# A change to a kernel

A Trainium2 kernel in raw Bass. Each change is traced through the code before it is run; then its result is given, and at the end why.

## The inputs

From the reference program:

~~~python
D_MODEL = 1024
BATCH = 1
SEQ = 512
DEPTH = 2
DEC_BATCH = 1
DEC_SEQ = 32
PAST_LEN = 512
CHUNK = 64
Q_BLOCK = 128
HEAD_DIM = 64
FOX_HEADS = 8
DIFF_HEADS = 4
RWKV_HEADS = 8
FOX_W = FOX_HEADS * HEAD_DIM
DIFF_W = DIFF_HEADS * 2 * HEAD_DIM
RWKV_W = RWKV_HEADS * HEAD_DIM
BRANCH_W = 512
N_BRANCH = 3
DECAY_LORA = 64
AAA_LORA = 64
GATE_LORA = 128
RWKV_IN = 3 * RWKV_W + DECAY_LORA + AAA_LORA + GATE_LORA
ROT_DIM = HEAD_DIM // 4
ROPE_THETA = 500000.0
N_MEM = 256
XATTN_HEADS = 4
XATTN_HEAD_DIM = 128
XATTN_W = XATTN_HEADS * XATTN_HEAD_DIM
FFN_HIDDEN = -(-8 * D_MODEL // (3 * 256)) * 256
IN_SPLITS = (FOX_W, FOX_W, FOX_W, FOX_HEADS, DIFF_W, DIFF_W, DIFF_W, RWKV_IN, N_BRANCH * D_MODEL)
IN_WIDTH = sum(IN_SPLITS)
RWKV_SPLITS = (RWKV_W, RWKV_W, RWKV_W, DECAY_LORA, AAA_LORA, GATE_LORA)
FORGET_BIAS_MEAN = 2.0
RMS_EPS = 1e-6
RWKV_GN_EPS = 64e-5
kernel_name = 'hybrid_fox_diff_rwkv7_stream_step'
~~~

The reference program's inputs, by name, type and shape:

~~~text
x_prompt: float32 [1, 512, 1024]
x_sample: float32 [1, 32, 1024]
mem_prompt: float32 [1, 256, 1024]
cache_fox_k: float32 [2, 1, 512, 8, 64]
cache_fox_v: float32 [2, 1, 512, 8, 64]
cache_fox_logf: float32 [2, 1, 512, 8]
cache_diff_k: float32 [2, 1, 512, 4, 2, 64]
cache_diff_v: float32 [2, 1, 512, 4, 128]
state_rwkv: float32 [2, 1, 8, 64, 64]
state_rwkv_shift: float32 [2, 1, 1792]
cache_mem_k: float32 [2, 1, 256, 4, 128]
cache_mem_v: float32 [2, 1, 256, 4, 128]
norm_mix_pre: float32 [2, 1024]
norm_mix_post: float32 [2, 1024]
w_in: float32 [2, 1024, 7944]
fox_forget_bias: float32 [2, 8]
diff_lambda: float32 [2, 4, 64]
diff_subln: float32 [2, 128]
rwkv_mu: float32 [2, 1792]
rwkv_w0: float32 [2, 512]
rwkv_w2: float32 [2, 64, 512]
rwkv_a0: float32 [2, 512]
rwkv_a2: float32 [2, 64, 512]
rwkv_g2: float32 [2, 128, 512]
rwkv_kk_scale: float32 [2, 512]
rwkv_ka: float32 [2, 512]
rwkv_rk: float32 [2, 8, 64]
rwkv_ln_gain: float32 [2, 512]
rwkv_ln_bias: float32 [2, 512]
w_branch: float32 [2, 3, 512, 1024]
w_out: float32 [2, 1024, 1024]
norm_x_pre: float32 [2, 1024]
norm_x_post: float32 [2, 1024]
norm_mem: float32 [2, 1024]
w_xq: float32 [2, 1024, 512]
w_xkv: float32 [2, 1024, 1024]
w_xo: float32 [2, 512, 1024]
norm_ffn_pre: float32 [2, 1024]
norm_ffn_post: float32 [2, 1024]
w_ffn_in: float32 [2, 1024, 5632]
w_ffn_out: float32 [2, 2816, 1024]
~~~

## The kernel

This version passes the check below. Parts that the changes do not touch are left out, as marked.

~~~python
from contextlib import ExitStack
import math
import numpy as np
import concourse.bass as bass
from concourse import mybir
F32 = mybir.dt.float32
BF16 = mybir.dt.bfloat16
F32R = mybir.dt.float32r
ACT = mybir.ActivationFunctionType
ALU = mybir.AluOpType
AX = mybir.AxisListType
ds = bass.ds
D_MODEL, SEQ, DEPTH, DEC_SEQ, PAST = 1024, 512, 2, 32, 512
# ... lines 14 to 19 left out
P = 128
T = SEQ + DEC_SEQ
HT = T // 2
KM = D_MODEL // P
TP = 9 * CHUNK
KF = FFN // P
# ... lines 26 to 60 left out
for _name, _w in (("ident", 128), ("stack", 192), ("bdones", 128), ("rot", 128), ("mfox", 128), ("mdiff", 128),
# ... lines 62 to 68 left out
for _name, _w in (("norm_mix_pre", 8), ("norm_mix_post", 8), ("norm_x_pre", 8), ("norm_x_post", 8), ("norm_mem", 8),
                  ("norm_ffn_pre", 8), ("norm_ffn_post", 8), ("rwkv_mu", 14), ("rwkv_w0", 4), ("rwkv_a0", 4),
                  ("rwkv_kk_scale", 4), ("rwkv_ka", 4), ("rwkv_rk", 4), ("rwkv_ln_gain", 4), ("rwkv_ln_bias", 4),
                  ("diff_subln", 1), ("state_rwkv_shift", 14)):
    _v[_name], NVEC_OF[_name] = _n, _w
# ... lines 74 to 79 stand in the diff
    c = np.zeros((P, NCONST), np.float32)
    def put(name, a):
        c[:, _c[name][0]:_c[name][1]] = a
    i64 = np.eye(64, dtype=np.float32)
    put("ident", np.eye(P))
    put("stack", np.tile(np.vstack([i64, i64]), (1, 3)))
    put("bdones", np.kron(np.eye(2), np.ones((64, 64))))
# ... lines 87 to 91 left out
    put("rot", rot)
    q, k = np.arange(P)[:, None], np.arange(P)[None, :]
    put("mfox", np.where(k <= q, 0.0, -1e30))
# ... lines 95 to 97 left out
    for name, m in (("up_d", -1.0 * ((r < s) & same)), ("up_s", r < s), ("up_i", r <= s),
                    ("lo_d", -1.0 * ((r > s) & same)), ("lo_o", (r > s) & ~same)):
        put(name, np.tile(np.vstack([m, m]), (1, 3)))
# ... lines 101 to 113 left out
def build_program(nc, A, C_const, C_rope, O):
# ... lines 115 to 119 left out
    with ExitStack() as ctx:
# ... lines 121 to 126 left out
        def sem(name):
            return ctx.enter_context(nc.semaphore(name))
# ... lines 129 to 133 left out
        brT, brTR = twins("brT", [P, 12, T])
# ... lines 135 to 148 left out
        PS = ctx.enter_context(nc.psum_tensor("PS", [P, 8, 512], F32))
# ... lines 150 to 153 left out
        def bank_on(b):
            return PS[:, b:min(b + 2, 8), :].rearrange("p a n -> p (a n)")
        def diff_scores(p, c):
            return pair(c) if DIFF_TILES[p] == 4 else PS[:, 2 * (p % 2) + c, :]
        def pair(q):
# ... lines 159 to 171 left out
        cv = carver(0)
# ... lines 173 to 175 left out
        cv = carver(FOX_BUF)
# ... lines 177 to 183 left out
        ONES = cv(SEQ)
        PAST_IN = FOX_BUF + 5 * T + 3 * (T + PAST) + 40 + 2 * T + SEQ
        HH = carver(NU - KM * T)(KM, T, of=UR)
        cv = carver(0)
        FQ, FK, FVR, FPK, FVT, FKT = ([], [], [], [], [], [])
        for _ in range(2):
            FQ.append(cv(2, T))
            FK.append(cv(2, T + PAST))
            FVR.append(cv(2, T))
            FPK.append(cv(2, 4, HEAD_DIM))
            FVT.append(cv(2, 9, HEAD_DIM))
# ... lines 195 to 201 stand in the diff
        DTMP, DST = cv(T), cv(3, 8)
        DQ, DK, DVR, DPK, DVT, DKT = ([], [], [], [], [], [])
        for h in range(2):
            if h == 1:
                cv = carver(FOX_BUF)
            DQ.append(cv(T))
            DK.append(cv(T + PAST))
            DVR.append(cv(T))
            DPK.append(cv(4, P))
            DVT.append(cv(9, P))
            DKT.append(cv(5, P))
        cv = carver(max(PAST_IN, 2 * FOX_BUF))
# ... lines 214 to 216 left out
        cv = carver(0)
# ... lines 218 to 221 left out
        LO = cv(12, T)
        cv = carver(0)
# ... lines 224 to 242 left out
        cv = carver(KM * T + T)
        YT, YL = cv(KM, T), carver(KM * T + T)(KM, T, of=UR)
# ... lines 245 to 251 left out
        cv = carver(KM * T + T)
# ... lines 253 to 258 left out
        XST = cv(3, 4)
        cv = carver(0)
# ... lines 261 to 264 left out
        cv = carver(KM * T + T)
        otok = cv(5, D_MODEL)
        ident_loaded, consts_loaded, x_loaded, x_put_act, setup_pe, consts_ready = (
            sem(n) for n in ("ident_loaded", "consts_loaded", "x_loaded", "x_put_act", "setup_pe", "consts_ready"))
        mem_loaded, mem_step, mem_turned, mem_ready = (sem("mem_" + n) for n in ("loaded", "step", "turned", "ready"))
        sq_added, far_half = sem("sq_added"), sem("far_half")
        slot_loaded = [sem(f"slot_loaded{i}") for i in range(RING)]
        split_done, part_used, x_split = sem("split_done"), sem("part_used"), sem("x_split")
        tile_done, tile_freed_act, tile_freed_dve = sem("tile_done"), sem("tile_freed_act"), sem("tile_freed_dve")
        bar = sem("phase_ended")
        vec_loaded, vec_turned, vec_ready = sem("vec_loaded"), sem("vec_turned"), sem("vec_ready")
        sq_act, sq_dve, sums_done, rstd_ready, h_ready = (
            sem(n) for n in ("sq_act", "sq_dve", "sums_done", "rstd_ready", "h_ready"))
        est_stored, est_free = [sem(f"est_stored{i}") for i in range(4)], sem("est_free")
        fx_free, df_free = ([sem(f"{n}_free{h}") for h in range(2)] for n in ("fx", "df"))
        rw_free = sem("rw_free")
        xs_free = sem("xs_free")
        rw_gate_loaded = sem("rw_gate_loaded")
        lf_step, lf_turned, lf_put, lf_stored, dc_ready = (
            sem(n) for n in ("lf_step", "lf_turned", "lf_put", "lf_stored", "dc_ready"))
# ... lines 285 to 292 stand in the diff
        (df_rot, df_rotated, df_scores, df_max, df_exp, df_comb, df_turned, df_put, df_out, df_sq, df_sum, df_rs,
         df_evac) = (sem("df_" + n) for n in ("rot", "rotated", "scores", "max", "exp", "comb", "turned", "put",
                                             "out", "sq", "sum", "rs", "evac"))
        lo_loaded, lo_mixed, lo_act, lo_done, lo_evac_act, lo_evac_dve, lo_stored = (
            sem("lo_" + n) for n in ("loaded", "mixed", "act", "done", "evac_act", "evac_dve", "stored"))
        (rw_loaded, rw_in, rw_sum, rw_clip, rw_exps, rw_chain, rw_state, rw_final, rw_fin, rw_stored) = (
            sem("rw_" + n) for n in ("loaded", "in", "sum", "clip", "exps", "chain", "state", "final", "fin",
                                     "stored"))
        rp_y, rp_mean, rp_yc, rp_sq, rp_var, rp_rs, rp_done = (
            sem("rp_" + n) for n in ("y", "mean", "yc", "sq", "var", "rs", "done"))
        rw_mm, rw_ev, rw_eva = ([sem(f"rw_{n}{g}") for g in range(3)] for n in ("mm", "ev", "eva"))
        xa_loaded, xa_stored, xa_scores, xa_max, xa_exp, xa_norm, xa_turned, xa_put, xa_out, xa_evac = (
            sem("xa_" + n) for n in ("loaded", "stored", "scores", "max", "exp", "norm", "turned", "put", "out",
                                     "evac"))
        end_turned, end_put, end_stored, end_put2 = (
            sem("end_" + n) for n in ("turned", "put", "stored", "put2"))
        fx_rows, shift_stored, lo_w_loaded = (
            sem(n) for n in ("fx_rows", "shift_stored", "lo_w_loaded"))
        lam_step, x_updated = sem("lam_step"), sem("x_updated")
        y_ready, g_ready = sem("y_ready"), sem("g_ready")
        gt_done, gt_evac, gt_cast, gt_free = sem("gt_done"), sem("gt_evac"), sem("gt_cast"), sem("gt_free")
        gt_stored = [sem("gt_stored0"), sem("gt_stored1")]
        gs_loaded, gs_ready, gs_free = [sem(f"gs_loaded{i}") for i in range(4)], sem("gs_ready"), sem("gs_free")
        late_done, late_evac, late_free = sem("late_done"), sem("late_evac"), sem("late_free")
        late_stored = [sem(f"late_stored{i}") for i in range(4)]
        settled = sem("settled")
        NBAR = 5
        def settle(eng):
            eng.sem_inc(settled, 1)
# ... lines 322 to 332 left out
        def _(sp):
            sp.dma_start(const("ident"), C_const[:, 0:P]).then_inc(ident_loaded, 16)
# ... lines 335 to 342 left out
            with sp.Fori(0, DEPTH) as l:
# ... lines 344 to 359 left out
                def branch_loads():
                    def fox_loads(it):
# ... lines 362 to 370 left out
                        for h in range(2):
# ... lines 372 to 382 left out
                            load(FVT[b][:, h, 5:9, :], hd("cache_fox_v")).then_inc(s, 16)
# ... lines 384 to 428 left out
                    for i in range(2):
                        r = R_RW + 1536 + P * i
                        load(LX[:, i, 1:SEQ + 1], proj_d[r:r + P, 0:SEQ]).then_inc(lo_loaded, 16)
# ... lines 432 to 442 left out
                    for p in range(RWKV_HEADS // 2):
                        sp.wait_ge(rw_free, l * 4 + p + 1)
                        for i in (1, 0, 2):
                            r = p * P + R_RW + 512 * i
                            load(W_RAW[:, i, 1:SEQ + 1], proj_d[r:r + P, 0:SEQ]).then_inc(rw_loaded, 16)
                            load(W_RAW[:, i, SEQ + 2:T + 2], proj_d[r:r + P, SEQ:T]).then_inc(rw_loaded, 16)
# ... lines 449 to 501 left out
            for b in range(5):
                sp.wait_ge(*((end_put, 5 + b // 2 + 1) if b % 2 == 0 else (end_put2, b // 2 + 1)))
                to = y_prompt[0, b * P:(b + 1) * P, 512:] if b < 4 else y_sample[0, :, 512:]
                sp.dma_start(to, otok[0:P if b < 4 else DEC_SEQ, b, 512:]).then_inc(far_half, 16)
            sp.wait_ge(far_half, 6 * 16)
        @block.tensor
        def _(pe):
            mm, tr = pe.matmul, pe.transpose
            ident = const("ident")
            pe.wait_ge(ident_loaded, 16)
            def setup():
                for a in range(KM):
# ... lines 514 to 521 left out
                    tr(PS[:, q + 1, 2 * P:2 * P + DEC_SEQ], xtok[0:DEC_SEQ, 4, a * P:(a + 1) * P],
                       ident[0:DEC_SEQ, 0:DEC_SEQ]).then_inc(setup_pe, 1)
# ... lines 524 to 558 left out
            def dense_split(l, g, q, v, rhs, first=True, last=True, it=0, per=0, per_v=None, need=None, exact=False,
                            rot=4, ready=None):
                pe.wait_ge(split_done, l * SPLITS + v + 2 + it * (per if per_v is None else per_v))
# ... lines 562 to 576 left out
                ins.then_inc(tile_done if last else part_used, 1)
# ... lines 578 to 594 left out
            with pe.Fori(0, DEPTH) as l:
# ... lines 596 to 598 left out
                tr(PS[:, 4, 0:NVEC], VR[0:NVEC, :], ident[0:NVEC, 0:NVEC]).then_inc(vec_turned, 1)
# ... lines 600 to 604 left out
                for v in range(2, N_IN):
# ... lines 606 to 612 left out
                    if v == FORGET_AT + 3:
# ... lines 614 to 617 left out
                        tr(PS[0:DEC_SEQ, 7, 32:40], AF[0:8, SEQ:T], ident[0:8, 0:8]).then_inc(lf_turned, 1)
                def late(s):
# ... lines 620 to 625 left out
                    for k in range(k0, k0 + 4):
                        xhi, xlo = of_h_split(k)
                        whi, wlo = (w[:, v % 2, k, :] for w in (WHI, WLO))
                        for i, (w, x) in enumerate(((whi, xhi), (whi, xlo), (wlo, xhi))):
                            ins = mm(PS[:, 7, 0:HT], w, half(x, h), start=(k == 0 and i == 0), stop=(k == 7 and i == 2))
# ... lines 631 to 633 left out
                late(0)
                pe.wait_ge(tile_freed_act, l * TILES + G_IN + N_IN + 4)
                pe.wait_ge(tile_freed_dve, l * TILES + G_IN + N_IN + 4)
# ... lines 637 to 662 stand in the diff
                    def fox_scores(k):
# ... lines 664 to 670 stand in the diff
                        if i < 4:
                            n = (i + 1) * P
                            q = FQ[it % 2][0:66, h, i * P:(i + 1) * P]
# ... lines 674 to 680 stand in the diff
                            ins = mm(PS[0:32, b + 1, 0:32], identb[0:32, 0:32], mfoxb[0:32, 0:32], start=False,
                                     stop=True)
# ... lines 683 to 690 stand in the diff
                        else:
                            for t in range(5):
                                w = P if t < 4 else DEC_SEQ
# ... lines 694 to 731 stand in the diff
                for it in range(DIFF_HEADS // 2):
                    g = pe.snap(l * 2 + it)
                    for h in range(2):
# ... lines 735 to 740 stand in the diff
                                pe.wait_ge(df_rs, g * 2 + h)
                                settle(pe)
                            if i == 1:
                                pe.wait_ge(df_evac, g * 2 + h + 1)
                                settle(pe)
                            for s in range(2):
                                ins = mm(PS[:, 2 * i + s, 0:HT], const("rot"), half(src, s), start=True,
                                         stop=True)
                            ins.then_inc(df_rot, 1)
                            if i == 0 and (it, h) != (0, 0):
# ... lines 751 to 757 stand in the diff
                        ins.then_inc(df_turned, 1)
                        for t in range(4):
                            ins = tr(PS[:, 5, t * P:(t + 1) * P], DPK[h][:, t, :], ident)
# ... lines 761 to 766 left out
                        for t in range(4):
                            ins = tr(PS[:, 4, t * P:(t + 1) * P], DK[h][:, t * P:(t + 1) * P], ident)
                        ins.then_inc(df_turned, 1)
                        pe.wait_ge(df_put, g * 18 + 9 * h + 2)
                        tr(PS[0:32, 5, 0:P], DVR[h][:, SEQ:T], ident)
                        tr(PS[0:32, 5, P:2 * P], DK[h][:, SEQ:T], ident).then_inc(df_turned, 1)
# ... lines 773 to 775 left out
                        def scores(p):
# ... lines 777 to 1115 left out
                for n in range(N_FFO):
                    k0 = 0
                    for part, kn in enumerate(FFO_SPLIT):
                        dense_split(l, G_FFO + n, n % 3, V_FFO + 3 * n + part,
                                    lambda k, k0=k0: (GH[:, k0 + k, :], GL[:, k0 + k, :]), first=(part == 0),
                                    last=(part == 2), rot=3, ready=(g_ready, l * KF + k0) if n == 0 else None)
# ... lines 1122 to 1124 left out
            for c in range(2):
                pe.wait_ge(x_updated, DEPTH * 24 + 4 * c + 4)
                for b in range(5):
# ... lines 1128 to 1131 left out
                    for a in range(4):
                        ins = tr(PS[0:w, j % 8, a * P:(a + 1) * P], xT[:, 4 * c + a, b * P:b * P + w], ident)
                    ins.then_inc(end_turned, 1)
        @block.scalar
        def _(act):
            def f(out, in_, func, **kw):
                return act.activation(out, in_, func, **kw)
            def copy(out, in_):
                return act.copy(out, in_)
            def exps_and_logs():
                act.preload_act_table_set("natural_log_exp_and_others")
            def sigmoids_and_tanhs():
                act.preload_act_table_set("sigmoid_and_others")
            exps_and_logs()
# ... lines 1146 to 1152 stand in the diff
            act.drain()
            def norm_square(l, k, a):
                act.wait_ge(x_updated, l * 24 + 4 * k + a + 1)
                f(SQ[:, a, :], xT[:, a, :], ACT.Square).then_inc(sq_act, 1)
            def norm_rstd(l, k):
                act.wait_ge(sums_done, l * 6 + k + 1)
                for h in range(2):
                    f(half(RS, h), PS[:, SUM_OF[k] + h, 0:HT], ACT.Ln, scale=1.0 / D_MODEL, bias=eps[:, 0:1])
                act.drain()
                f(RS, RS, ACT.Exp, scale=-0.5)
# ... lines 1163 to 1171 left out
            with act.Fori(0, DEPTH) as l:
# ... lines 1173 to 1183 left out
                for v, j in enumerate(IN_ORDER):
# ... lines 1185 to 1198 left out
                    if v == FORGET_AT + 4:
                        act.wait_ge(lf_turned, 2 * l + 2)
                        copy(LFT[:, 0:4, :].rearrange("p a b -> p (a b)"), PS[:, 7, 0:32])
                        copy(LFT[0:DEC_SEQ, 4, :], PS[0:DEC_SEQ, 7, 32:40])
                        act.drain().then_inc(lf_put, 1)
                def late_put(q):
                    act.wait_ge(late_free, l * 2 * N_LATE + q + 1)
                    act.wait_ge(late_done, l * 2 * N_LATE + q + 1)
# ... lines 1207 to 1236 stand in the diff
                            copy(FPT[:, k % 2, 0:P], b[:, 0:P])
                            copy(FPT[0:32, k % 2, P:P + 32], b[0:32, P:P + 32])
                            act.drain().then_inc(fx_put, 1)
                    for k in range(12):
                        if k == 0:
                            fox_prologue(0)
                        if k == 4:
                            fox_prologue(1)
                        if k < 10:
# ... lines 1246 to 1253 stand in the diff
                        act.wait_ge(df_turned, g * 18 + 9 * h + 1)
                        copy(DVT[h][:, 0:4, :].rearrange("p a b -> p (a b)"), PS[:, 4, :]).then_inc(df_put, 1)
# ... lines 1256 to 1266 left out
                        for k in range(7):
                            if k < 5:
                                i = DIFF_TILES[k]
                                m, n = (P, (i + 1) * P) if i < 4 else (DEC_SEQ, T)
                                for c in range(2):
                                    act.wait_ge(df_max, g * 20 + 10 * h + 2 * k + c + 1)
                                    f(DPB[0:m, k % 3, c, 0:n], diff_scores(k, c)[0:m, 0:n], ACT.Exp,
                                      bias=DST[0:m, k % 3, c:c + 1], accum_out=DST[0:m, k % 3, 2 + c:3 + c])
# ... lines 1275 to 1319 left out
                for p in range(4):
                    for i in range(3):
                        j = 3 * p + i
                        act.wait_ge(lo_done, l * 12 + j + 1)
                        for s in range(2):
                            src, to = PS[:, 2 * (j % 3) + s, 0:HT], half(LO[:, 4 * i + p, :], s)
# ... lines 1326 to 1339 left out
                for it in range(RWKV_HEADS // 4):
                    for p in range(2):
# ... lines 1342 to 1358 left out
                        def evac(s, gr):
# ... lines 1360 to 1376 left out
                        def skip(gr):
                            act.sem_inc(rw_eva[gr], 1)
# ... lines 1379 to 1406 left out
                act.sem_inc(tile_freed_act, N_BR)
# ... lines 1408 to 1412 left out
                for n in range(N_OUT):
                    put_squared(l, 1, G_OUT, n)
                    if n == 0:
                        act.wait_ge(mem_loaded, 16 * (l + 1))
                        for t in range(2):
                            f(brT[:, 2 * t, :], mtok[:, t, 0:T], ACT.Square, accum_out=small[:, 2 * t:2 * t + 1])
                            f(brT[:, 2 * t + 1, 0:D_MODEL - T], mtok[:, t, T:D_MODEL], ACT.Square,
                              accum_out=small[:, 2 * t + 1:2 * t + 2])
# ... lines 1421 to 1448 left out
                for k in range(22):
                    if k < 20:
                        m = P if k % 5 < 4 else DEC_SEQ
                        act.wait_ge(xa_max, l * 20 + k + 1)
                        f(XP[0:m, k % 3, :], PS[0:m, k % 3, 0:N_MEM], ACT.Exp, bias=XST[0:m, k % 3, 0:1],
                          accum_out=XST[0:m, k % 3, 1:2])
# ... lines 1455 to 1482 left out
            for c in range(2):
                for b in range(0, 5, c + 1):
                    w = P if b < 4 else DEC_SEQ
# ... lines 1486 to 1488 left out
        def _(dve):
            tt, ts, stt, copy = dve.tensor_tensor, dve.tensor_scalar, dve.scalar_tensor_tensor, dve.tensor_copy
# ... lines 1491 to 1493 left out
            dve.memset(eps[:, 2:3], 10.0 * math.log(2.0))
            dve.sem_inc(tile_freed_dve, 4)
# ... lines 1496 to 1502 stand in the diff
                copy(xT[:, a, 2 * P:T], PS[:, 3 + 2 * (a % 3), 0:T - 2 * P]).then_inc(x_updated, 1)
            dve.wait_ge(ident_loaded, 16)
            dve.wait_ge(consts_loaded, 16)
            copy(identb[:, :], const("ident"))
# ... lines 1507 to 1561 left out
            with dve.Fori(0, DEPTH) as l:
# ... lines 1563 to 1586 left out
                for v, j in enumerate(IN_ORDER):
                    tile(l, G_IN + v)
                    split_unit(l, v + 2)
                    if j is None:
# ... lines 1591 to 1593 left out
                        dve.sem_inc(tile_freed_dve, 1)
# ... lines 1595 to 1608 left out
                    if v == FORGET_AT + 3:
# ... lines 1610 to 1612 left out
                        dve.tensor_tensor_scan(DC[0:8, SEQ:T], ones_row[:, 0:DEC_SEQ], LFX[0:8, SEQ:T],
                                               DC[0:8, T + PAST - 1:T + PAST], ALU.mult, ALU.add)
                        dve.drain()
                        ts(NDC[0:8, :], DC[0:8, :], -1.0, None, ALU.mult)
                        dve.drain().then_inc(dc_ready, 1)
                def late_split(n):
                    dve.wait_ge(late_done, l * 2 * N_LATE + 2 * n + 2)
                    split_unit(l, V_LATE + n + 2)
                for it in range(FOX_HEADS // 2):
                    g = dve.snap(l * 4 + it)
                    def fox_max(k):
# ... lines 1624 to 1659 stand in the diff
                            dve.wait_ge(est_free, l * 12 + 16)
                            dve.wait_ge(lf_stored, (l + 1) * 64)
# ... lines 1662 to 1669 stand in the diff
                    g = dve.snap(l * 2 + it)
                    for h in range(2):
                        for i, x in enumerate((DQ[h], DK[h])):
# ... lines 1673 to 1679 left out
                            if i == 0:
                                ts(x, x, HEAD_DIM ** -0.5, None, ALU.mult)
                                dve.drain()
                            dve.sem_inc(df_rotated, 1)
# ... lines 1684 to 1756 left out
                for it in range(RWKV_HEADS // 4):
                    for p in range(2):
                        g = dve.snap((l * 2 + it) * 2 + p)
                        X = (Rx, Kx, Vx)
# ... lines 1761 to 1821 left out
                        for gr in range(3):
                            dve.sem_inc(rw_ev[gr], 1)
                        gate_rest(q0 + 3, it)
                        def evac(s, gr):
# ... lines 1826 to 1873 left out
                        for c in range(9):
                            dve.wait_ge(rw_state, g * 10 + c + 2)
                            to = c + 1 if c < 7 else c + 2
# ... lines 1877 to 1900 left out
                with dve.Fori(0, 2) as it:
                    for n in range(12):
                        i, to = n % 3, YT[:, ds(it * 4 + n // 3, 1), :]
# ... lines 1904 to 1920 left out
                dve.sem_inc(tile_freed_dve, N_OUT)
# ... lines 1922 to 1945 left out
                dve.sem_inc(tile_freed_dve, N_MEMKV)
# ... lines 1947 to 1951 left out
                def x_evac(h):
                    dve.wait_ge(xa_out, l * 4 + h + 1)
                    copy(OX[:, h, :], pair(3)[:, 0:T]).then_inc(xa_evac, 1)
# ... lines 1955 to 1971 left out
                dve.sem_inc(tile_freed_dve, N_XO)
# ... lines 1973 to 2005 left out
                dve.sem_inc(tile_freed_dve, N_FFO)
# ... lines 2007 to 2020 left out
        def _(pool):
            dma = pool.dma_start
            def wait(sem_, value):
                pool.wait_ge(sem_, value)
                settle(pool)
            for s_ in (*fx_free, *fx_free, *df_free, xs_free, gt_free, gt_free):
                pool.sem_inc(s_, 1)
            pool.sem_inc(late_free, 4)
            pool.sem_inc(est_free, 4)
            with pool.Fori(0, DEPTH) as l:
# ... lines 2031 to 2047 left out
                wait(vec_loaded, (l + 1) * 16 * 19)
                wait(plf_loaded, (l + 1) * 16)
                phase_end(pool, l, 0)
                def est_kept(e):
                    wait(est_stored[e % 4], 16 * (l * 3 + e // 4 + 1))
                    pool.sem_inc(est_free, 1)
                e = 0
                for v, j in enumerate(IN_ORDER):
                    if j is None:
                        continue
                    wait(tile_freed_act, l * TILES + G_IN + v + 5)
                    wait(tile_freed_dve, l * TILES + G_IN + v + 5)
# ... lines 2060 to 2063 left out
                    if v == FORGET_AT + 5:
                        wait(dc_ready, l + 1)
                        dma(dcum_d[0], DC[0:8, :]).then_inc(lf_stored, 16)
                        dma(dcum_d[1], NDC[0:8, :]).then_inc(lf_stored, 16)
                        wait(lf_put, l + 1)
                        dma(p_fox_logf[ds(l, 1)].rearrange("l b (t p) h -> p (l b t) h", p=P), LFT[:, 0:4, :]) \
                            .then_inc(lf_stored, 16)
                        dma(s_fox_logf[ds(l, 1)].rearrange("l b t h -> (l b t) h"), LFT[0:DEC_SEQ, 4, :]) \
# ... lines 2072 to 2074 left out
                def late_kept(q):
                    wait(late_stored[q % 4], 16 * (l * (N_LATE // 2) + q // 4 + 1))
                    pool.sem_inc(late_free, 1)
                def late_store(q):
                    wait(late_evac, l * 2 * N_LATE + q + 2)
                    r, h = (12 + q // 2) * P, q % 2
                    dma(proj_d[r:r + P, h * HT:(h + 1) * HT], ESTL[:, q % 4, :]).then_inc(late_stored[q % 4], 16)
                    if q >= 2:
                        late_kept(q - 2)
# ... lines 2084 to 2090 stand in the diff
                            dma(os_[ds(l, 1), :, :, it * 2 + h, :].rearrange("l b t d -> (l b t) d"),
                                t[it % 2][0:DEC_SEQ, h, 4, :]).then_inc(fx_stored[h], 16)
# ... lines 2093 to 2099 stand in the diff
                    g = pool.snap(l * 2 + it)
                    for h in range(2):
                        q0 = 24 + 7 * (2 * it + h)
                        late_store(q0)
                        wait(df_put, g * 18 + 9 * h + 4)
# ... lines 2105 to 2107 left out
                        dma(s_diff_v[ds(l, 1), :, :, ds(it * 2 + h, 1), :].rearrange("l b t h d -> (l b t h) d"),
                            DVT[h][0:DEC_SEQ, 4, :]).then_inc(df_stored[h], 16)
# ... lines 2110 to 2117 left out
                        wait(df_evac, g * 2 + h + 2)
                        wait(df_stored[h], (g + 1) * 64)
                        pool.sem_inc(df_free[h], 1)
# ... lines 2121 to 2127 left out
                def gate_kept(q, it=0):
                    wait(gt_stored[q % 2], 32 * (l * 12 + q // 2 + 1 + it * 4))
                    pool.sem_inc(gt_free, 1)
                def gate_store(q, it=0):
                    for h in range(2):
                        wait(gt_evac, l * 48 + 2 * q + h + 3 + it * 16)
# ... lines 2134 to 2139 left out
                wait(lo_evac_dve, l + 1)
# ... lines 2141 to 2143 left out
                wait(lo_stored, 16 * (l + 1))
                phase_end(pool, l, 2)
                for it in range(RWKV_HEADS // 4):
                    for p in range(2):
# ... lines 2148 to 2151 left out
                        wait(rw_fin, g + 1)
# ... lines 2153 to 2158 left out
                        wait(rw_stored, (g + 1) * 64)
                        pool.sem_inc(xs_free, 1)
                        wait(rp_done, g + 1)
                gate_kept(23)
                wait(shift_stored, (l + 1) * 32)
                phase_end(pool, l, 3)
                wait(gs_free, l * 24 + 28)
                dma(mtok[:, :, :], A["mem_prompt"].rearrange("b (t p) d -> p (b t) d", p=P)).then_inc(mem_loaded, 16)
                wait(sums_done, l * 6 + 2)
# ... lines 2168 to 2173 left out
                wait(xa_stored, (l + 1) * 32)
            for b in range(5):
                pool.wait_ge(end_put, b + 1)
                to = y_prompt[0, b * P:(b + 1) * P, 0:512] if b < 4 else y_sample[0, :, 0:512]
                dma(to, otok[0:P if b < 4 else DEC_SEQ, b, 0:512]).then_inc(end_stored, 16)
# ... lines 2179 to 2191 left out
def kernel(**inputs):
# ... lines 2193 to 2203 left out
    for name, a in zip(("const", "rope"), constants()):
        arrays[f"in_{name}_dram"] = a
        tables.append(nc.dram_tensor(f"in_{name}_dram", a.shape, _mybir.dt.from_np(a.dtype), kind="ExternalInput").ap())
# ... lines 2207 to 2211 left out
~~~

## The check

Each version is built for the chip and then run in the instruction-level simulator with its race detector on. The run must end, and the outputs must be finite and agree with the reference within bounds. A version can fail by a data race, a semaphore race, a deadlock, NaN or inf, wrong values, a read of memory that it has not written, or a refusal by the build. The simulator fills memory that was never written with NaN and refuses most reads of bytes that still belong to an earlier tile.

## Change 1, to the kernel above

~~~diff
--- before.py
+++ after.py
@@ -74,6 +74,25 @@
     _n += _w
 NVEC = _n
 FOX_TILES = tuple((0, i) for i in (0, 1, 4, 2, 3)) + tuple((1, i) for i in (0, 1, 2, 4, 3))
+FOX_PUTS, FOX_OUTS = 72, 40
+def fox_jobs():
+    order = []
+    for it in range(4):
+        for k in range(13):
+            if k in (0, 4):
+                order += [(it, x, k // 4) for x in "vkp"]
+            if k == 2 and it > 0:
+                order += [(it - 1, "f", n) for n in range(2)]
+            if 2 <= k <= 11:
+                order.append((it, "t", k - 2))
+            if k >= 3:
+                order.append((it, "o", k - 3))
+    order += [(3, "f", n) for n in range(2)]
+    return order
+FOX_ORDER = fox_jobs()
+FOX_BANK = {key: 4 + n % 3 for n, key in enumerate(FOX_ORDER)}
+FOX_COUNT = {key: 1 + sum((x[1] == "o") == (key[1] == "o") for x in FOX_ORDER[:n]) for n, key in enumerate(FOX_ORDER)}
+FOX_LAST = {key: FOX_ORDER[n - 3] if n >= 3 else None for n, key in enumerate(FOX_ORDER)}
 DIFF_TILES = (4, 0, 1, 2, 3)
 RW_LOADS = 10
 def constants():
@@ -195,7 +214,8 @@
             FKT.append(cv(2, 5, HEAD_DIM))
         cv = carver(max(PAST_IN, 2 * FOX_BUF))
         FP, FPT = cv(3, T), cv(2, 5 * P)
-        FST = cv(3, 4)
+        FST = cv(4, 4)
+        FO = cv(5, P)
         ESTL = carver(NU - KM * T - 4 * HT)(4, HT)
         cv = carver(0)
         ROPE = cv(2, T)
@@ -285,8 +305,8 @@
         plf_loaded = sem("plf_loaded")
         fx_loaded = [[sem(f"fx_loaded{b}{h}") for h in range(2)] for b in range(2)]
         fx_stored = [sem("fx_stored0"), sem("fx_stored1")]
-        fx_scaled, fx_scores, fx_max, fx_exp, fx_norm, fx_turned, fx_put, fx_out, fx_evac = (
-            sem("fx_" + n) for n in ("scaled", "scores", "max", "exp", "norm", "turned", "put", "out", "evac"))
+        fx_scaled, fx_scores, fx_max, fx_exp, fx_turned, fx_put, fx_out, fx_evac = (
+            sem("fx_" + n) for n in ("scaled", "scores", "max", "exp", "turned", "put", "out", "evac"))
         rope_loaded = sem("rope_loaded")
         df_loaded = [sem("df_loaded0"), sem("df_loaded1")]
         df_stored = [sem("df_stored0"), sem("df_stored1")]
@@ -637,26 +657,28 @@
                 settle(pe)
                 for it in range(FOX_HEADS // 2):
                     g = pe.snap(l * 4 + it)
-                    job = [0]
-                    def put_bank():
-                        j = job[0]
-                        job[0] += 1
-                        pe.wait_ge(fx_put, g * 16 + j + 1)
-                        settle(pe)
-                        return PS[:, 4 + j % 2, :]
+                    def put_bank(key):
+                        last = FOX_LAST[key]
+                        if last is not None:
+                            if last[1] == "o":
+                                pe.wait_ge(fx_evac, l * FOX_OUTS + FOX_COUNT[last])
+                            else:
+                                pe.wait_ge(fx_put, l * FOX_PUTS + FOX_COUNT[last])
+                            settle(pe)
+                        return PS[:, FOX_BANK[key], :]
                     def fox_prologue(h):
                         pe.wait_ge(fx_loaded[it % 2][h], (l * 2 + it // 2 + 1) * 16 * 7)
-                        b = put_bank()
+                        b = put_bank((it, "v", h))
                         for t in range(5):
                             w = P if t < 4 else DEC_SEQ
                             ins = tr(b[0:w, t * 64:(t + 1) * 64], FVR[it % 2][0:64, h, t * P:t * P + w], ident[0:64, 0:64])
                         ins.then_inc(fx_turned, 1)
-                        b = put_bank()
+                        b = put_bank((it, "k", h))
                         for t in range(5):
                             w = P if t < 4 else DEC_SEQ
                             ins = tr(b[0:w, t * 64:(t + 1) * 64], FK[it % 2][0:64, h, t * P:t * P + w], ident[0:64, 0:64])
                         ins.then_inc(fx_turned, 1)
-                        b = put_bank()
+                        b = put_bank((it, "p", h))
                         for t in range(4):
                             ins = tr(b[0:64, t * P:(t + 1) * P], FPK[it % 2][:, h, t, :], ident)
                         ins.then_inc(fx_turned, 1)
@@ -664,7 +686,7 @@
                         h, i = FOX_TILES[k]
                         if i == 0:
                             pe.wait_ge(fx_scaled, g * 2 + h + 1)
-                            pe.wait_ge(fx_put, g * 16 + (3, 8)[h] + 2)
+                            pe.wait_ge(fx_put, l * FOX_PUTS + FOX_COUNT[(it, "p", h)])
                         if k >= 3:
                             pe.wait_ge(fx_exp, g * 10 + k - 2)
                         b = k % 3
@@ -674,7 +696,6 @@
                             mm(PS[:, b, 0:n], q, FK[it % 2][0:66, h, 0:n], start=True, stop=False)
                             ins = mm(PS[:, b, n - P:n], identb[:, :], mfoxb[:, :], start=False, stop=True)
                         else:
-                            pe.wait_ge(fx_evac, g * 2 + h + 2)
                             q = FQ[it % 2][0:66, h, SEQ:T]
                             mm(PS[0:32, b, :], q, FK[it % 2][0:66, h, T:T + PAST], start=True, stop=True)
                             mm(PS[0:32, b + 1, 0:32], q, FK[it % 2][0:66, h, SEQ:T], start=True, stop=False)
@@ -683,8 +704,9 @@
                         ins.then_inc(fx_scores, 1)
                     def fox_turn(k):
                         h, i = FOX_TILES[k]
-                        pe.wait_ge(fx_norm, g * 10 + k + 1)
-                        b = put_bank()
+                        pe.wait_ge(fx_exp, g * 10 + k + 1)
+                        settle(pe)
+                        b = put_bank((it, "t", k))
                         if i < 4:
                             for t in range(i + 1):
                                 ins = tr(b[:, t * P:(t + 1) * P], FP[:, k % 3, t * P:(t + 1) * P], ident)
@@ -694,38 +716,43 @@
                                 ins = tr(b[0:w, t * 32:(t + 1) * 32], FP[0:32, k % 3, t * P:t * P + w],
                                          ident[0:32, 0:32])
                         ins.then_inc(fx_turned, 1)
-                    jobs_of = []
                     def fox_values(k):
                         h, i = FOX_TILES[k]
-                        pe.wait_ge(fx_put, g * 16 + jobs_of[k] + 1 + 2)
-                        if i == 0:
-                            pe.wait_ge(fx_evac, g * 2 + h + 1)
-                        o = slice(64 * h, 64 * h + 64)
+                        pe.wait_ge(fx_put, l * FOX_PUTS + FOX_COUNT[(it, "t", k)])
+                        settle(pe)
+                        b = put_bank((it, "o", k))
                         if i < 4:
                             for t in range(i + 1):
-                                ins = mm(PS[o, 6, i * P:(i + 1) * P], FVT[it % 2][:, h, t, :],
-                                         FPT[:, k % 2, t * P:(t + 1) * P], start=(t == 0), stop=(t == i))
+                                ins = mm(b[:, 0:64], FPT[:, k % 2, t * P:(t + 1) * P], FVT[it % 2][:, h, t, :],
+                                         start=(t == 0), stop=(t == i))
                         else:
                             for t in range(4):
-                                mm(PS[o, 3, 64:96], FVT[it % 2][:, h, 5 + t, :], FPT[:, k % 2, t * 32:(t + 1) * 32],
+                                mm(b[0:32, 0:64], FPT[:, k % 2, t * 32:(t + 1) * 32], FVT[it % 2][:, h, 5 + t, :],
                                    start=(t == 0), stop=False)
-                            ins = mm(PS[o, 3, 64:96], FVT[it % 2][0:32, h, 4, :], FPT[0:32, k % 2, 128:160], start=False,
+                            ins = mm(b[0:32, 0:64], FPT[0:32, k % 2, 128:160], FVT[it % 2][0:32, h, 4, :], start=False,
                                      stop=True)
-                        if k % 5 == 4:
-                            ins.then_inc(fx_out, 1)
+                        ins.then_inc(fx_out, 1)
+                    def fox_final(pair):
+                        pe.wait_ge(fx_evac, l * FOX_OUTS + 10 * (pair + 1))
+                        settle(pe)
+                        b = put_bank((pair, "f", 0))
+                        for i in range(4):
+                            ins = tr(b[:, i * P:(i + 1) * P], FO[:, i, :], ident)
+                        ins.then_inc(fx_turned, 1)
+                        b = put_bank((pair, "f", 1))
+                        tr(b[:, 0:DEC_SEQ], FO[0:DEC_SEQ, 4, :], ident[0:DEC_SEQ, 0:DEC_SEQ]).then_inc(fx_turned, 1)
                     for k in range(13):
                         if k == 0:
                             fox_prologue(0)
                         if k == 4:
                             fox_prologue(1)
-                        if k < 10 and k != 8:
+                        if k < 10:
                             fox_scores(k)
                         if k < (12 if it else 11):
                             late(12 * it + k + (0 if it else 1))
-                        if k == 8:
-                            fox_scores(k)
+                        if k == 2 and it > 0:
+                            fox_final(it - 1)
                         if 2 <= k <= 11:
-                            jobs_of.append(job[0])
                             fox_turn(k - 2)
                         if k >= 3:
                             fox_values(k - 3)
@@ -735,6 +762,7 @@
                         s0 = 4 * 12 + 14 * (2 * it + h)
                         if (it, h) == (0, 0):
                             late(s0)
+                            fox_final(3)
                         pe.wait_ge(df_loaded[h], (g + 1) * 16 * 5)
                         for i, src in enumerate((DQ[h], DK[h])):
                             if i == 0 and (it, h) != (0, 0):
@@ -751,7 +779,7 @@
                                 late(s0)
                             if i == 0 and (it, h) == (0, 0):
                                 late(s0 + 1)
-                                pe.wait_ge(fx_evac, l * 8 + 10)
+                                pe.wait_ge(fx_put, (l + 1) * FOX_PUTS)
                                 settle(pe)
                         for t in range(4):
                             ins = tr(PS[:, 4, t * P:(t + 1) * P], DVR[h][:, t * P:(t + 1) * P], ident)
@@ -1146,7 +1174,6 @@
             act.sem_inc(tile_freed_act, 4)
             act.sem_inc(gt_evac, 2)
             act.sem_inc(late_evac, 1)
-            act.sem_inc(fx_put, 2)
             for a in range(KM):
                 act.wait_ge(setup_pe, a + 1)
                 copy(xT[:, a, 0:2 * P], PS[:, 2 + 2 * (a % 3), 0:2 * P]).then_inc(x_put_act, 1)
@@ -1207,30 +1234,32 @@
                     copy(ESTL[:, q % 4, :], PS[:, 7, 0:HT]).then_inc(late_evac, 1)
                 for it in range(FOX_HEADS // 2):
                     g = act.snap(l * 4 + it)
-                    job = [0]
-                    def next_job():
-                        j = job[0]
-                        job[0] += 1
-                        act.wait_ge(fx_turned, g * 16 + j + 1)
-                        return PS[:, 4 + j % 2, :]
+                    def next_job(key):
+                        act.wait_ge(fx_turned, l * FOX_PUTS + FOX_COUNT[key])
+                        return PS[:, FOX_BANK[key], :]
                     def fox_prologue(h):
-                        for to in (FVT, FKT):
-                            b = next_job()
+                        for to, x in ((FVT, "v"), (FKT, "k")):
+                            b = next_job((it, x, h))
                             copy(to[it % 2][:, h, 0:4, :].rearrange("p a b -> p (a b)"), b[:, 0:256])
                             copy(to[it % 2][0:DEC_SEQ, h, 4, :], b[0:DEC_SEQ, 256:320])
                             act.drain().then_inc(fx_put, 1)
-                        b = next_job()
+                        b = next_job((it, "p", h))
                         copy(FK[it % 2][0:64, h, T:T + PAST], b[0:64, :]).then_inc(fx_put, 1)
+                    def fox_final(pair):
+                        b = next_job((pair, "f", 0))
+                        copy(brT[:, pair, 0:SEQ], b).then_inc(fx_put, 1)
+                        b = next_job((pair, "f", 1))
+                        copy(brT[:, pair, SEQ:T], b[:, 0:DEC_SEQ]).then_inc(fx_put, 1)
                     def fox_exp(k):
                         i = FOX_TILES[k][1]
                         act.wait_ge(fx_max, g * 10 + k + 1)
                         m, n = (P, (i + 1) * P) if i < 4 else (DEC_SEQ, T)
-                        f(FP[0:m, k % 3, 0:n], bank_on(k % 3)[0:m, 0:n], ACT.Exp, bias=FST[0:m, k % 3, 0:1],
-                          accum_out=FST[0:m, k % 3, 1:2])
+                        f(FP[0:m, k % 3, 0:n], bank_on(k % 3)[0:m, 0:n], ACT.Exp, bias=FST[0:m, k % 4, 0:1],
+                          accum_out=FST[0:m, k % 4, 1:2])
                         act.drain().then_inc(fx_exp, 1)
                     def fox_put(k):
                         i = FOX_TILES[k][1]
-                        b = next_job()
+                        b = next_job((it, "t", k))
                         if i < 4:
                             copy(FPT[:, k % 2, 0:(i + 1) * P], b[:, 0:(i + 1) * P]).then_inc(fx_put, 1)
                         else:
@@ -1246,8 +1275,12 @@
                             fox_exp(k)
                         if k % 2 == (1 if it else 0):
                             late_put(6 * it + k // 2)
+                        if k == 2 and it > 0:
+                            fox_final(it - 1)
                         if k >= 2:
                             fox_put(k - 2)
+                    if it == 3:
+                        fox_final(3)
                 for it in range(DIFF_HEADS // 2):
                     g = act.snap(l * 2 + it)
                     for h in range(2):
@@ -1496,7 +1529,6 @@
             for s_ in (split_done, rw_free):
                 dve.sem_inc(s_, 1)
             dve.sem_inc(gs_free, 4)
-            dve.sem_inc(fx_evac, 2)
             dve.sem_inc(df_evac, 1)
             for a in range(KM):
                 dve.wait_ge(setup_pe, a + 1)
@@ -1624,36 +1656,35 @@
                         h, i = FOX_TILES[k]
                         m, n = (P, (i + 1) * P) if i < 4 else (DEC_SEQ, T)
                         dve.wait_ge(fx_scores, g * 10 + k + 1)
-                        dve.tensor_reduce(FST[0:m, k % 3, 0:1], bank_on(k % 3)[0:m, 0:n], AX.X, ALU.max,
+                        dve.tensor_reduce(FST[0:m, k % 4, 0:1], bank_on(k % 3)[0:m, 0:n], AX.X, ALU.max,
                                           negate=True).then_inc(fx_max, 1)
-                    def fox_norm(k):
-                        h, i = FOX_TILES[k]
-                        m, n = (P, (i + 1) * P) if i < 4 else (DEC_SEQ, T)
+                    def fox_inverse(k):
+                        m = P if FOX_TILES[k][1] < 4 else DEC_SEQ
                         dve.wait_ge(fx_exp, g * 10 + k + 1)
-                        dve.reciprocal(FST[0:m, k % 3, 2:3], FST[0:m, k % 3, 1:2])
+                        dve.reciprocal(FST[0:m, k % 4, 2:3], FST[0:m, k % 4, 1:2])
                         dve.drain()
-                        ts(FP[0:m, k % 3, 0:n], FP[0:m, k % 3, 0:n], FST[0:m, k % 3, 2:3], None, ALU.mult) \
-                            .then_inc(fx_norm, 1)
                     def fox_scale(h):
                         dve.wait_ge(fx_loaded[it % 2][h], (l * 2 + it // 2 + 1) * 16 * 7)
                         ts(FQ[it % 2][0:64, h, :], FQ[it % 2][0:64, h, :], HEAD_DIM ** -0.5, None, ALU.mult).then_inc(fx_scaled, 1)
-                    def fox_evac(h):
-                        dve.wait_ge(fx_out, g * 2 + h + 1)
-                        r = slice(64 * h, 64 * h + 64)
-                        copy(brT[r, it, 0:SEQ], PS[r, 6, :])
-                        copy(brT[r, it, SEQ:T], PS[r, 3, 64:96])
-                        dve.drain().then_inc(fx_evac, 1)
-                    for k in range(11):
+                    def fox_evac(k):
+                        h, i = FOX_TILES[k]
+                        m = P if i < 4 else DEC_SEQ
+                        dve.wait_ge(fx_out, g * 10 + k + 1)
+                        ts(FO[0:m, i, 64 * h:64 * h + 64], PS[0:m, FOX_BANK[(it, "o", k)], 0:64], FST[0:m, k % 4, 2:3], None,
+                           ALU.mult).then_inc(fx_evac, 1)
+                    for k in range(14):
                         if k == 0:
                             fox_scale(0)
                         if k == 4:
                             fox_scale(1)
-                        if k == 8:
-                            fox_evac(0)
                         if k < 10:
                             fox_max(k)
-                        if k >= 1:
-                            fox_norm(k - 1)
+                        if k >= 4:
+                            fox_evac(k - 4)
+                        if 1 <= k <= 10:
+                            fox_inverse(k - 1)
+                        if k == 12:
+                            late_split(3 * it + 2)
                         if k in (3, 8):
                             late_split(3 * it + k // 8)
                         if (it, k) == (0, 3):
@@ -1662,8 +1693,6 @@
                             dve.memset(FQ[1][64:66, :, :], 1.0)
                             dve.memset(FK[1][64:66, :, :], 1.0)
                             dve.drain().then_inc(fx_rows, 1)
-                    late_split(3 * it + 2)
-                    fox_evac(1)
                 dve.wait_ge(rope_loaded, 16 * (l + 1))
                 settle(dve)
                 for it in range(DIFF_HEADS // 2):
@@ -2084,7 +2113,7 @@
                 for it in range(FOX_HEADS // 2):
                     g = pool.snap(l * 4 + it)
                     for h in range(2):
-                        wait(fx_put, g * 16 + (3, 8)[h] + 2)
+                        wait(fx_put, l * FOX_PUTS + FOX_COUNT[(it, "p", h)])
                         for t, op, os_ in ((FVT, p_fox_v, s_fox_v), (FKT, p_fox_k, s_fox_k)):
                             dma(op[ds(l, 1), :, :, it * 2 + h, :].rearrange("l b (t p) d -> p (l b t) d", p=P),
                                 t[it % 2][:, h, 0:4, :]).then_inc(fx_stored[h], 16)
@@ -2093,7 +2122,7 @@
                         for q in ((0, 1), (2, 3, 4, 5))[h]:
                             late_store(6 * it + q)
                     for h in range(2):
-                        wait(fx_evac, g * 2 + h + 3)
+                        wait(fx_evac, l * FOX_OUTS + 10 * it + 5 * (h + 1))
                         wait(fx_stored[h], (g + 1) * 64)
                         pool.sem_inc(fx_free[h], 1)
                 for it in range(DIFF_HEADS // 2):
~~~

### Trace

1. Hunks in order.
- Tables: `FOX_ORDER`, `FOX_BANK` (PSUM banks 4, 5, 6 in rotation), `FOX_COUNT`, `FOX_LAST`.
- Buffers: `FST` grows from 3 to 4 slots; `FO = cv(5, P)` is new.
- Semaphores: `fx_norm` goes.
- PE: `put_bank(key)` waits for the third job back. `fox_scores` loses a `fx_evac` wait. `fox_turn` waits on `fx_exp`. `fox_values` swaps its operands and writes a rotated bank. `fox_final` is new. The wait before the diff transposes moves to `fx_put`.
- ACT: the initial `fx_put` increment of 2 goes, `next_job(key)` is keyed, and `fox_final` writes `brT`.
- DVE: the initial `fx_evac` increment of 2 goes. `fox_norm` becomes `fox_inverse`, `fox_evac(k)` scales into `FO`, and the loop runs 14 trips.
- Pool: two wait targets change.

2. Counts. Per `it` the non-"o" jobs are 6 prologue, 10 "t" and 2 "f" jobs. Four times 18 gives 72, equal to `FOX_PUTS`. The "o" jobs are 4 times 10 = 40, equal to `FOX_OUTS`. `fx_out` targets `g * 10 + k + 1` with g = 4l + it, so a layer adds 40. The totals agree.

3. Do PE and ACT visit the jobs in list order? PE per trip does prologue, scores, late, final, turn, values. The list per trip is v/k/p, f, t, o. ACT does prologue, exp, late_put, final, put. The order of non-"o" jobs is the same on both, with `fox_final(3)` last on both. `fx_turned` and `fx_put` therefore count the same jobs.

4. FP slots: `fox_exp(k)` overwrites FP[k%3], last read by turn(k-3). ACT ran `fox_put(k-3)` in trip k-1, and that waits on `fx_turned` for it. Closed by `next_job((it, "t", k))`.

5. FPT slots: put(k) overwrites FPT[k%2], read by values(k-2). PE issues values(k-2) in trip k+1 and turn(k) in trip k+2. The Trainium skill's TensorE page says matmuls start and complete in program order, so `fx_turned` for t(k) covers values(k-2).

6. FST with 4 slots: max(k) writes column 0 of slot k%4 before evac(k-4) reads column 2 of that slot, so the columns differ. exp(k) writes column 1, last read by inverse(k-4) in DVE trip k-3, earlier than max(k). inverse(k-1) writes column 2 of slot (k-1)%4 in trip k, whose last reader evac(k-5) ran in trip k-1. The reciprocal is followed by `dve.drain()` before any evac uses it. At the `it` boundary inverse(8) ran in trip 9 and evac(8) in trip 12, both before the next inverse(0).

7. New operands: `ts` reads one PSUM tensor plus an SBUF [P,1] scalar and writes SBUF, legal for VectorE. The values matmul gives tokens on partitions and 64 columns, for decode `b[0:32, 0:64]`, within a bank. The contraction sizes match: 128 for full tiles, 32 for `FVT[0:32, h, 4, :]`. `fox_final` transposes 128 tokens by both heads into rows 0–127, matching the old `brT` layout.

8. Now the bank waits, indices by hand for it = 0:
- k=0: v0 is n=0 (bank 4), k0 is n=1 (bank 5), p0 is n=2 (bank 6).
- k=2: t0 is n=3 (bank 4).
- k=3: t1 is n=4 (bank 5), o0 is n=5 (bank 6).
- k=4: v1 is n=6 (bank 4), k1 is n=7 (bank 5), p1 is n=8 (bank 6).

`FOX_LAST` gives v1 → t0, k1 → t1, p1 → o0.

9. First trips. PE trip 2: t0 needs v0's put, which ACT trip 0 gives. Trip 3: t1 needs k0's put, also given. o0 needs p0's put, given. `fox_scores(3)` has been issued in trip 3 and needs `fx_exp` 1, given. values(0) then raises `fx_out` to 1.

10. PE trip 4 starts with `if k == 4: fox_prologue(1)`, ahead of `fox_scores(k)`. v1 needs the put of t0, ACT trip 2. k1 needs the put of t1, ACT trip 3, which follows exp(3), max(3) and scores(3), all available. Then `put_bank((it, "p", 1))` finds `last[1] == "o"` and runs `pe.wait_ge(fx_evac, l * FOX_OUTS + FOX_COUNT[last])`, that is fx_evac ≥ 1 at l = 0.

11. Who raises `fx_evac` to 1? Only the DVE `fox_evac(0)`, since `dve.sem_inc(fx_evac, 2)` is deleted. It is guarded by `if k >= 4: fox_evac(k - 4)`, so it belongs to DVE trip 4. In that trip the code runs `fox_scale(1)`, then `if k < 10: fox_max(k)`, and only then the evac. `fox_max(4)` does `dve.wait_ge(fx_scores, g * 10 + k + 1)`, fx_scores ≥ 5.

12. Who brings `fx_scores` to 5? `fox_scores(4)` on PE, after `fox_prologue(1)` in the same trip. PE has issued scores 0 to 3, so the count is 4. PE waits for evac(0), DVE waits in max(4) for scores(4), and scores(4) is behind the PE wait. Both streams are in order.

13. Could another increment break the cycle? A surplus on `fx_scores` would let every max read before its scores were written, so the printed target `g * 10 + k + 1` implies none. ACT does not raise `fx_evac`, and `fx_put` is not what this wait tests. Is `fox_scale(1)` an earlier stop? It needs only loads. The cycle depends on no timing.

14. Does a steady trip suffer the same? At trip k, t(k-2) looks back to o(k-5), evacuated in DVE trip k-1 after max(k-1), whose scores PE has issued. That is free. o(k-3) looks back to t(k-3), put in ACT trip k-1, also free. At the tail, o9 looks back to o7, evacuated in trip 11, free. Only the inserted prologue shifts the lookback onto o0 before the current scores.

15. Remaining places. Moved `late_split(3 * it + 2)` in DVE trip 12 needs late step 12·it+11, issued in PE trip 10 or 11, before values(9). Pool's `fx_evac` targets 10·it+5 and 10·it+10 follow completed values. `FO` plus one `FST` slot add 644 words before `ESTL`; the carver base is not shown in full, so overlap cannot be summed. Earlier users of bank 6 are fenced by the printed `tile_freed_*` waits.

16. Weighing: the buffer rotations hold, and the possible space overlap is unproven. The cycle between `put_bank` for p1 and `fox_max(4)` is met in the first layer, first `it`, on every schedule. The forecast is a hang.

Verdict before the run: it deadlocks (chance of passing: 3 in 100).

### Result

The version deadlocked.

~~~text
DeadlockException: Deadlock detected!
simulate(): machine quiescent with 9 timeline(s) still parked — deadlock:
  Core 0: PE waits for DVE, DVE waits for PE.
  The program has branches, so an instruction said to be still to come may never run.
  Core 0: PE is stuck at I-2990 (EventSemaphore, just before kernel.py:683): fx_evac (Sem162) is 0 and must be >= 1. DVE I-17624 (TensorScalarPtr, kernel.py:1673) would add 1, but comes 1 instruction after I-17622, where DVE is stuck; 39 more instructions would add to it.
  Core 0: DVE is stuck at I-17622 (TensorReduce, kernel.py:1659): fx_scores (Sem156) is 4 and must be >= 5. PE I-2874 (Matmult, kernel.py:697) adds 1 on each pass of its loop, and PE is stuck in that loop at I-2990; 39 more instructions would add to it.
  Core 0: SP is stuck at I-332 (DMACopy, kernel.py:397): fx_free0 (Sem136) is 2 and must be >= 3. PL I-21647 (EventSemaphore) would add 1, but comes 32 instructions after I-21582, where PL is stuck; 3 more instructions would add to it.
  Core 0: ACT is stuck at I-14542 (TensorCopy, kernel.py:1168): fx_turned (Sem159) is 7 and must be >= 8. PE I-2851 (Matmult, kernel.py:674) adds 1 on each pass of its loop, and PE is stuck in that loop at I-2990; 71 more instructions would add to it.
  Core 0: PL is stuck at I-
~~~

## Trying a fix

Steps 10 to 12 found it: PE I-2990 is p1's wait for `fx_evac` 1; DVE I-17622 is `fox_max(4)`, short of `fx_scores` 5. The repair must let `fox_evac(0)` run without `fox_scores(4)`; putting each evacuation before that trip's maximum does so at every trip.

~~~diff
--- before.py
+++ after.py
@@ -1678,8 +1678,8 @@
                         if k == 4:
                             fox_scale(1)
+                        if k >= 4:
+                            fox_evac(k - 4)
                         if k < 10:
                             fox_max(k)
-                        if k >= 4:
-                            fox_evac(k - 4)
                         if 1 <= k <= 10:
                             fox_inverse(k - 1)
~~~

In DVE trip k, `fox_evac(k - 4)` needs values issued in PE trip k-1, which need no maximum later than k-1. Evac(0) therefore frees bank 6 for p1 before `fox_max(4)`. The two calls touch different `FST` columns, and all counts stay. The risk left is hidden by the first stop: overlap of the longer buffers with `ESTL`, or an unprinted wait on the recounted semaphores. Chance of passing: 82 in 100.

The patched version passed the check.

The run confirms the cure in the simulator; the patched version was not run on a chip. The "must" before the patch was too strict: `fox_scores(4)` is of head 0 and needs nothing of `fox_prologue(1)`, so issuing it ahead of that prologue would also open the cycle (not run). The run also clears the risks that the forecast named, the longer buffers and the unprinted waits, for this check. The patch gives up one freedom: `fox_max(k)` now stands behind `fox_evac(k - 4)` and its wait on `fx_out`. The bank rotation and the scaling into `FO` stay whole. The printed code shows no second place to mend.

## Why change 1 failed

The rule comes from the code and the message: each stream takes its waits in order, so a wait cannot be met by an increment that stands behind work the waiting stream issues only later.

Before the change, `put_bank` waited only on ACT's `fx_put`, and the values had PSUM places of their own. Where PE did wait on `fx_evac` ahead of scores, DVE ran `fox_evac(0)` before `fox_max(8)`.

A chip would hang too (not run); the Trainium skill's page on debugging hangs lists unsatisfiable semaphore waits as a cause.

The trace in hindsight. The verdict before the run was right. Steps 10 to 12 decided it, and the message prints the same values. Recounted against the code, the totals of 72 and 40 jobs, the bank of n=8 and its lookback to job 5 hold.

Step 15 rested partly on left-out lines: the carver base behind `FO`, and the earlier users of bank 6. The deadlock does not test them; the patched version passes with the same `FO` layout and banks, which settles them for the simulator only. The trace named no second fault, and the run of the patched version showed none.

To carry over. When a PSUM bank rotation is shared by jobs freed by other engines, find, for each job and above all for one inserted out of the steady pattern, the job it looks back to, and check that the freeing instruction does not stand behind a wait on work the requester issues only later.
